# A change to a kernel

A Trainium2 kernel in Tile. Each change is traced through the code before it is run; then its result is given, and at the end why.

## The inputs

From the reference program:

~~~python
D_MODEL = 1024
BATCH = 1
SEQ = 256
DEPTH = 2
DEC_BATCH = 1
DEC_SEQ = 32
PAST_LEN = 256
CHUNK = 64
N_META = 16
WINDOW = 128
WINDOW_CHUNKS = WINDOW // CHUNK
SWA_CACHE = min(WINDOW, PAST_LEN)
ATTN_HEADS = 8
ATTN_KV_HEADS = 2
HEAD_DIM = 64
GROUP = ATTN_HEADS // ATTN_KV_HEADS
ATTN_SCALE = HEAD_DIM ** -0.5
RET_HEADS = 8
RET_DK = 64
RET_DV = 64
ATTN_WIDTH = ATTN_HEADS * HEAD_DIM
KV_WIDTH = ATTN_KV_HEADS * HEAD_DIM
RET_QK_WIDTH = RET_HEADS * RET_DK
RET_V_WIDTH = RET_HEADS * RET_DV
MIX_WIDTH = ATTN_WIDTH + RET_V_WIDTH
IN_WIDTH = ATTN_WIDTH + 2 * KV_WIDTH + 2 * RET_QK_WIDTH + 2 * RET_V_WIDTH
SPLIT_POINTS = (ATTN_WIDTH,
                ATTN_WIDTH + KV_WIDTH,
                ATTN_WIDTH + 2 * KV_WIDTH,
                ATTN_WIDTH + 2 * KV_WIDTH + RET_QK_WIDTH,
                ATTN_WIDTH + 2 * KV_WIDTH + 2 * RET_QK_WIDTH,
                ATTN_WIDTH + 2 * KV_WIDTH + 2 * RET_QK_WIDTH + RET_V_WIDTH)
D_FF = 2816
ROPE_BASE = 10000.0
def setup_inputs(seed: int = 0) -> dict:
    key = jax.random.key(seed)
    ks = jax.random.split(key, 20)
    def nrm(k, shape, scale):
        return scale * jax.random.normal(k, shape, jnp.float32)
    def gain(k, shape):
        return 1.0 + 0.1 * jax.random.normal(k, shape, jnp.float32)
    return {
        'x_prompt': nrm(ks[0], (BATCH, SEQ, D_MODEL), 1.0),
        'x_sample': nrm(ks[1], (DEC_BATCH, DEC_SEQ, D_MODEL), 1.0),
        'cache_swa_k': nrm(ks[2], (DEPTH, DEC_BATCH, SWA_CACHE, ATTN_KV_HEADS, HEAD_DIM), 1.0),
        'cache_swa_v': nrm(ks[3], (DEPTH, DEC_BATCH, SWA_CACHE, ATTN_KV_HEADS, HEAD_DIM), 1.0),
        'state_ret': nrm(ks[4], (DEPTH, DEC_BATCH, RET_HEADS, RET_DK, RET_DV), 1.0),
        'meta_tokens': nrm(ks[5], (N_META, D_MODEL), 1.0),
        'w_in': nrm(ks[6], (DEPTH, D_MODEL, IN_WIDTH), D_MODEL ** -0.5),
        'w_out': nrm(ks[7], (DEPTH, MIX_WIDTH, D_MODEL), MIX_WIDTH ** -0.5),
        'attn_sinks': nrm(ks[8], (DEPTH, ATTN_HEADS), 0.5),
        'ffn1_w_in': nrm(ks[9], (DEPTH, D_MODEL, 2 * D_FF), D_MODEL ** -0.5),
        'ffn1_w_out': nrm(ks[10], (DEPTH, D_FF, D_MODEL), D_FF ** -0.5),
        'ffn2_w_in': nrm(ks[11], (DEPTH, D_MODEL, 2 * D_FF), D_MODEL ** -0.5),
        'ffn2_w_out': nrm(ks[12], (DEPTH, D_FF, D_MODEL), D_FF ** -0.5),
        'norm_ffn1_pre': gain(ks[13], (DEPTH, D_MODEL)),
        'norm_ffn1_post': gain(ks[14], (DEPTH, D_MODEL)),
        'norm_mix_pre': gain(ks[15], (DEPTH, D_MODEL)),
        'norm_mix_post': gain(ks[16], (DEPTH, D_MODEL)),
        'norm_ffn2_pre': gain(ks[17], (DEPTH, D_MODEL)),
        'norm_ffn2_post': gain(ks[18], (DEPTH, D_MODEL)),
        'final_norm': gain(ks[19], (D_MODEL,)),
    }
def setup_inputs(seed=0):
    import zlib
    import numpy as np
    out = dict(_drawn_inputs(seed))
    spreads = {}
    factors = {'attn_sinks': 8.0}
    for name, (base, spread) in spreads.items():
        noise = np.random.default_rng([zlib.crc32(name.encode()), seed]).standard_normal(out[name].shape)
        drawn = base * np.exp(spread * noise) if base else spread * noise
        out[name] = __import__('jax').numpy.asarray(drawn.astype(out[name].dtype))
    for name, factor in factors.items():
        out[name] = (out[name] * factor).astype(out[name].dtype)
    return out
~~~

## The kernel

This version passes the check below. Parts that the changes do not touch are left out, as marked.

~~~python
from contextlib import ExitStack
import numpy as np
import concourse.bass as bass
import concourse.tile as tile
from concourse import mybir
from concourse._compat import with_exitstack
F32 = mybir.dt.float32
F32R = mybir.dt.float32r
ACTF = mybir.ActivationFunctionType
ALU = mybir.AluOpType
AXX = mybir.AxisListType.X
P = 128
DM = 1024
KD = DM // P
DEPTH = 2
NMETA = 16
SEQ = 256
DEC = 32
CH = 64
N = NMETA + SEQ + DEC
SA = NMETA + SEQ
DFF = 2816
KF = DFF // P
INW = 2816
H = 8
HD = 64
TEND = SEQ + CH
EPS = 1e-6
TT = ((0, 128), (128, 128), (256, 48))
C_RK, C_RQ, C_RV, C_Q, C_K, C_G = 1280, 768, 1792, 0, 512, 2304
WIN = {1: (0, 80), 2: (0, 144), 3: (16, 208), 4: (80, 272)}
VP = {"E": (0, 80), "F": (80, 144), "G": (16, 144), "I": (144, 272), "S": (272, 304)}
PIECES = {1: (("E", 80),), 2: (("E", 80), ("F", 64)), 3: (("G", 128), ("I", 64)), 4: (("F", 64), ("I", 128))}
BUFS = 10
AHEAD = 8
RAWS = 4
def shape_tables():
    pos = np.concatenate([np.arange(CH - NMETA, TEND), np.arange(DEC)]).astype(np.float64)
    f = 10000.0 ** (-np.arange(HD // 2, dtype=np.float64) / (HD // 2))
    fr = np.tile(f, 4)
# ... lines 41 to 49 left out
    same = ((key >= 256) & (key < SA) & (qi < SA)) | ((key >= SA) & (qi >= SA))
# ... lines 51 to 70 left out
def tile_hybrid_step(ctx, tc, I, O):
    nc = tc.nc
    PE, ACT, DVE, POOL, SP = nc.tensor, nc.scalar, nc.vector, nc.gpsimd, nc.sync
    const = ctx.enter_context(tc.tile_pool(name="const", bufs=1))
    wp = ctx.enter_context(tc.tile_pool(name="wp", bufs=1))
    ap = ctx.enter_context(tc.tile_pool(name="ap", bufs=1))
    ps = ctx.enter_context(tc.tile_pool(name="ps", bufs=8, space=bass.MemoryType.PSUM))
    ctx.enter_context(tc.manual_schedule())
    def bank():
        return ps.tile([P, 512], F32, tag="bk", name="bk")
    chunks = []
    def ch_ffn_in(w):
        v = w.rearrange("(k p) (s c) -> p k s c", p=P, s=2)
        for g in range(KF // 2):
            for kk in range(KD // 2):
                chunks.append((v[:, 2 * kk:2 * kk + 2, :, g * 256:(g + 1) * 256], dict(k=2, s=2)))
    def ch_cols(w, c0, nk):
        v = w.rearrange("(k p) c -> p k c", p=P)
        for kk in range(nk // 2):
            chunks.append((v[:, 2 * kk:2 * kk + 2, c0:c0 + 512], dict(k=2)))
    def ch_pair(w, c0):
        v = w.rearrange("(k p) c -> p k c", p=P)
        for kk in range(KD // 4):
            chunks.append((v[:, 4 * kk:4 * kk + 4, c0:c0 + 256], dict(k=4)))
    def ch_qkv(w):
        v = w[:, 0:1024].rearrange("(k p) (s c) -> p k s c", p=P, s=2)
        for kk in range(KD // 2):
            chunks.append((v[:, 2 * kk:2 * kk + 2, :, 0:256], dict(k=2, s=2)))
    for l in range(DEPTH):
        ch_ffn_in(I["ffn1_w_in"][l])
        ch_cols(I["ffn1_w_out"][l], 0, KF)
        ch_cols(I["ffn1_w_out"][l], 512, KF)
        ch_qkv(I["w_in"][l])
        for c0 in (C_Q + 256, C_RK, C_RQ, C_RV, C_RK + 256, C_RQ + 256, C_RV + 256, C_G, C_G + 256):
            ch_pair(I["w_in"][l], c0)
        ch_cols(I["w_out"][l], 0, KD)
        ch_cols(I["w_out"][l], 512, KD)
        ch_ffn_in(I["ffn2_w_in"][l])
        ch_cols(I["ffn2_w_out"][l], 0, KF)
        ch_cols(I["ffn2_w_out"][l], 512, KF)
    raws, split = {}, {}
    st = {"dma": 0, "split": 0, "use": 0, "free": 0, "cap": 1 << 30, "ramp": 0}
    def load_to(c):
        while st["dma"] < min(c, len(chunks)):
            src, dims = chunks[st["dma"]]
            r = wp.tile([P, 1024], F32, tag="raw", bufs=RAWS, name="raw")
            if "s" in dims:
                v = r.rearrange("p (k s c) -> p k s c", **dims)
                for s in range(2):
                    SP.dma_start(out=v[:, :, s], in_=src[:, :, s])
            else:
                SP.dma_start(out=r.rearrange("p (k c) -> p k c", **dims), in_=src)
            raws[st["dma"]] = r
            st["dma"] += 1
    def split_one():
# ... lines 126 to 128 left out
        hi = wp.tile([P, 512], F32R, tag="hi", bufs=BUFS, name="hi")
        lo = wp.tile([P, 512], F32R, tag="lo", bufs=BUFS, name="lo")
        ACT.activation(out=hi, in_=r, func=ACTF.Copy)
        DVE.tensor_tensor(out=lo, in0=r, in1=hi.bitcast(F32), op=ALU.subtract)
# ... lines 133 to 137 left out
    def advance(most=2):
        while most and st["split"] < min(st["free"] + AHEAD, 2 * len(chunks)) and st["split"] < st["cap"]:
            split_one()
            most -= 1
    def piece():
        i = st["use"]
        st["use"] += 1
        while st["split"] <= i:
            split_one()
        return split.pop(i)
# ... lines 148 to 150 left out
    A, R = threads["a"], threads["r"]
    def tick(ns):
        clock[0] += ns
        advance()
        while later and later[0][0] <= clock[0]:
            later.pop(0)[1]()
        for nm, q in threads.items():
            if q and clock[0] >= q[0][1]:
                q.pop(0)[0]()
    def flush():
        while later:
            later.pop(0)[1]()
        while threads["a"] or threads["r"]:
            for q in threads.values():
                if q:
                    q.pop(0)[0]()
    def mm3(out, w, c, xh, xl, first, last):
        hi, lo = w
        a, b = hi[:, c * P:(c + 1) * P], lo[:, c * P:(c + 1) * P]
        PE.matmul(out=out, lhsT=a, rhs=xh, start=first, stop=False)
        PE.matmul(out=out, lhsT=b, rhs=xh, start=False, stop=False)
        PE.matmul(out=out, lhsT=a, rhs=xl, start=False, stop=last)
    def group4(nk, xh, xl, n, order, done):
        bk = [bank() for _ in range(4)]
        for k in range(nk - 2):
            w = piece()
            for m in range(4):
                mm3(bk[m][:, :n], w, m, xh(k), xl(k), k == 0, False)
            st["free"] += 1
            tick(1550)
        ws = [piece() for _ in range(2)]
        for i, m in enumerate(order):
            for j in range(2):
                k = nk - 2 + j
                mm3(bk[m][:, :n], ws[j], m, xh(k), xl(k), k == 0, k == nk - 1)
            done(m, bk)
            if i == 3:
                st["free"] += 2
            tick(775)
        return bk
    def group2(xh, xl, n, done):
        bk = [bank() for _ in range(2)]
# ... lines 193 to 206 left out
    def cload(name, shape, eng=ACT):
        t = const.tile(shape, F32, name="c_" + name)
        eng.dma_start(out=t, in_=I[name])
        return t
    ident = cload("ident", [P, P])
    x = ap.tile([P, KD, N], F32, tag="x", name="x")
    gcol = const.tile([P, 96], F32, name="gcol")
    ones = const.tile([P, P], F32, name="ones")
    DVE.memset(ones, 1.0)
    epst = const.tile([P, 1], F32, name="epst")
    DVE.memset(epst, EPS)
    with tc.tile_pool(name="xin", bufs=1, reuse_waits="tile") as xin:
        xtok = [xin.tile([P, DM], F32, name=f"xt{t}") for t in range(3)]
        gr = xin.tile([16, P], F32, name="gr")
# ... lines 221 to 228 left out
        for _ in range(12):
            PE.matmul(out=warm[:, 0:P], lhsT=ones, rhs=ones, start=True, stop=True)
        def x_in(hf):
            for t, (t0, tn) in enumerate(TT):
                b = bank()
                for k in range(4):
                    PE.transpose(out=b[:, k * P:k * P + tn], in_=xtok[t][0:tn, (4 * hf + k) * P:(4 * hf + k + 1) * P],
                                 identity=ident[0:tn, 0:tn])
                src = b.rearrange("p (k t) -> p k t", k=4)[:, :, 0:tn]
                dst = x[:, 4 * hf:4 * hf + 4, t0:t0 + tn]
                if t == 1:
                    ACT.activation(out=dst, in_=src, func=ACTF.Copy)
                else:
                    DVE.tensor_copy(dst, src)
        x_in(0)
        gb = bank()
        PE.transpose(out=gb[:, 0:16], in_=gr, identity=ident[0:16, 0:16])
        DVE.tensor_copy(gcol[:, 0:16], gb[:, 0:16])
        split_one()
        x_in(1)
    def gain(i, l, k):
        c = 16 * i + 8 * l + k
        return gcol[:, c:c + 1]
    rot = const.tile([P, 2, N], F32, name="rot")
    kdec = const.tile([P, 4, H], F32, name="kdec")
    gqt = const.tile([P, 4, DEC], F32, name="gqt")
    fint = const.tile([P, 8], F32, name="fint")
    blk = const.tile([P, P], F32, name="blk")
    sinkp = const.tile([P, DEPTH, 4], F32, name="sinkp")
    sinks = const.tile([P, DEPTH, 2], F32, name="sinks")
    sinkm = const.tile([P, 2], F32, name="sinkm")
    nsinkp = const.tile([P, DEPTH, 4], F32, name="nsinkp")
    nsinks = const.tile([P, DEPTH, 2], F32, name="nsinks")
    nsinkm = const.tile([P, 2], F32, name="nsinkm")
    sk = I["attn_sinks"]
    def sink_ap(off, dims):
        return bass.AP(tensor=sk.tensor, offset=off, ap=dims)
    gr5 = const.tile([80, P], F32, name="gr5")
    def late_gains():
        gb = bank()
        PE.transpose(out=gb[:, 0:80], in_=gr5, identity=ident[0:80, 0:80])
        DVE.tensor_copy(gcol[:, 16:96], gb[:, 0:80])
        for i in (1, 5):
            DVE.tensor_scalar(out=gcol[:, 16 * i:16 * i + 16], in0=gcol[:, 16 * i:16 * i + 16], scalar1=0.5,
                              scalar2=None, op0=ALU.mult)
# ... lines 274 to 285 left out
                POOL.dma_start(out=O["sample_swa_" + nm][l, 0, 0:P - DEC], in_=I["cache_swa_" + nm][l, 0, DEC:P])
        for a, b in ((nsinkp, sinkp), (nsinks, sinks), (nsinkm[0:64], sinkm[0:64])):
            POOL.tensor_scalar(out=a, in0=b, scalar1=-1.0, scalar2=None, op0=ALU.mult)
    def new_act():
        return [ap.tile([P, 4, N], F32R, tag="act", bufs=4, name="act") for _ in range(4)]
    def act_hi(k, ua, pre):
        ACT.activation(out=ua[k // 4][:, k % 4, T0:], in_=x[:, k, T0:], func=ACTF.Copy, scale=gain(*pre, k))
    def act_lo(k, ua, pre):
        DVE.scalar_tensor_tensor(out=ua[2 + k // 4][:, k % 4, T0:], in0=x[:, k, T0:], scalar=gain(*pre, k),
                                 in1=ua[k // 4][:, k % 4, T0:].bitcast(F32), op0=ALU.mult, op1=ALU.subtract)
    def stat_sq(k, acc):
        sq = ap.tile([P, N], F32, tag="sq", bufs=2, name="sq")
        ACT.activation(out=sq[:, T0:], in_=x[:, k, T0:], func=ACTF.Square)
        if k == 0:
            POOL.tensor_copy(acc[:, T0:], sq[:, T0:])
        else:
            POOL.tensor_tensor(out=acc[:, T0:], in0=acc[:, T0:], in1=sq[:, T0:], op=ALU.add)
    def small(name, tag=None, bufs=1):
        return ap.tile([P, N], F32, tag=tag or name, bufs=bufs, name=name)
    def pre_norm(pre, prev):
        ua = new_act()
        acc = small("acc")
        rb = small("rb")
        for k in range(KD + 1):
            if k < KD:
                if prev:
                    prev.step(k)
                act_hi(k, ua, pre)
            if k:
                act_lo(k - 1, ua, pre)
                stat_sq(k - 1, acc)
            if prev is None:
                split_one()
        st["cap"] = st["use"] + 14
        def stats():
            b = bank()
            PE.matmul(out=b[:, T0:N], lhsT=ones, rhs=acc[:, T0:], start=True, stop=True)
            sd = small("sd")
            if prev is None:
                ACT.activation(out=sd[:, T0:], in_=b[:, T0:N], func=ACTF.Sqrt, scale=1.0 / DM, bias=epst)
            else:
                DVE.scalar_tensor_tensor(out=sd[:, T0:], in0=b[:, T0:N], scalar=1.0 / DM, in1=prev.se[:, T0:], op0=ALU.mult,
                                         op1=ALU.add)
                ACT.activation(out=sd[:, T0:], in_=sd[:, T0:], func=ACTF.Sqrt)
            DVE.reciprocal(out=rb[:, T0:], in_=sd[:, T0:])
            st["cap"] = 1 << 30
        return (lambda k: ua[k // 4][:, k % 4, T0:]), (lambda k: ua[2 + k // 4][:, k % 4, T0:]), rb, stats
    T0 = 0
    class Post:
        def __init__(self, post):
            self.post = post
            self.yg = ap.tile([P, 4, N], F32, tag="act", bufs=4, name="yg")
            self.acc = small("acc")
            self.b2 = None
            self.last = None
        def done0(self, m, bk):
            y = bk[m][:, :N - T0]
            sq = ap.tile([P, N], F32, tag="sq", bufs=2, name="sq")
            ACT.activation(out=sq[:, T0:], in_=y, func=ACTF.Square)
            DVE.tensor_scalar(out=self.yg[:, m, T0:], in0=y, scalar1=gain(*self.post, m), scalar2=None, op0=ALU.mult)
            if m == 0:
                POOL.tensor_copy(self.acc[:, T0:], sq[:, T0:])
            else:
                POOL.tensor_tensor(out=self.acc[:, T0:], in0=self.acc[:, T0:], in1=sq[:, T0:], op=ALU.add)
        def done1(self, m, bk):
            self.bk = bk
            y = bk[m][:, :N - T0]
            sq = ap.tile([P, N], F32, tag="sq", bufs=2, name="sq")
            ACT.activation(out=sq[:, T0:], in_=y, func=ACTF.Square)
            if m < 3:
                DVE.tensor_tensor(out=self.acc[:, T0:], in0=self.acc[:, T0:], in1=sq[:, T0:], op=ALU.add)
            else:
                self.last = sq
        def finish(self):
            b = bank()
            PE.matmul(out=b[:, T0:N], lhsT=ones, rhs=self.acc[:, T0:], start=True, stop=False)
            PE.matmul(out=b[:, T0:N], lhsT=ones, rhs=self.last[:, T0:], start=False, stop=True)
            s = small("s")
            se = small("se")
            ACT.activation(out=s[:, T0:], in_=b[:, T0:N], func=ACTF.Sqrt, scale=1.0 / DM, bias=epst)
            self.s, self.se = s, se
        def step(self, k):
            if k == 0:
                for j in range(4, KD):
                    POOL.tensor_tensor(out=x[:, j, T0:], in0=x[:, j, T0:], in1=self.s[:, T0:], op=ALU.mult)
            if k < 4:
                DVE.tensor_tensor(out=x[:, k, T0:], in0=x[:, k, T0:], in1=self.s[:, T0:], op=ALU.mult)
            if k < 4:
                DVE.tensor_tensor(out=x[:, k, T0:], in0=x[:, k, T0:], in1=self.yg[:, k, T0:], op=ALU.add)
            else:
                DVE.scalar_tensor_tensor(out=x[:, k, T0:], in0=self.bk[k - 4][:, :N - T0], scalar=gain(*self.post, k),
                                         in1=x[:, k, T0:], op0=ALU.mult, op1=ALU.add)
            if k == KD - 1:
                ACT.activation(out=self.se[:, T0:], in_=self.s[:, T0:], func=ACTF.Square, scale=EPS ** 0.5)
        def unscale(self):
            rs = small("rs")
            DVE.reciprocal(out=rs[:, T0:], in_=self.s[:, T0:])
            for k in range(KD):
                POOL.tensor_tensor(out=x[:, k, T0:], in0=x[:, k, T0:], in1=rs[:, T0:], op=ALU.mult)
    def ffn(pre, post, prev, last=False):
        xh, xl, rb, stats = pre_norm(pre, prev)
        n = N - T0
        with tc.tile_pool(name="ffn", bufs=1, reuse_waits="tile") as fp:
            hh = [fp.tile([P, N], F32R, name=f"hh{j}") for j in range(KF)]
            hl = [fp.tile([P, N], F32R, name=f"hl{j}") for j in range(KF)]
# ... lines 391 to 393 left out
            def pair(g, j, bk):
                a = 2 * g + j
                tg = fp.tile([P, N], F32, tag="tg", bufs=2, name="tg")
                sg = fp.tile([P, N], F32, tag="sg", bufs=2, name="sg")
                tu = fp.tile([P, N], F32, tag="tu", bufs=2, name="tu")
                DVE.tensor_tensor(out=tg[:, T0:], in0=bk[j][:, :n], in1=rb[:, T0:], op=ALU.mult)
                ACT.activation(out=sg[:, T0:], in_=tg[:, T0:], func=ACTF.Silu)
                DVE.tensor_tensor(out=tu[:, T0:], in0=bk[2 + j][:, :n], in1=rb[:, T0:], op=ALU.mult)
                DVE.tensor_tensor(out=tu[:, T0:], in0=tu[:, T0:], in1=sg[:, T0:], op=ALU.mult)
                ACT.activation(out=hh[a][:, T0:], in_=tu[:, T0:], func=ACTF.Copy)
                DVE.tensor_tensor(out=hl[a][:, T0:], in0=tu[:, T0:], in1=hh[a][:, T0:].bitcast(F32), op=ALU.subtract)
            def done(g):
                def f(m, bk):
                    if g and m >= 2:
                        pair(g, m - 2, bk)
                return f
# ... lines 410 to 436 left out
    class Final:
        TN = 96
        def start(self, fp):
            self.fp = fp
            self.gf = fp.tile([P, DM], F32, name="gf")
            SP.dma_start(out=self.gf, in_=bass.AP(tensor=I["final_norm"].tensor, offset=0, ap=[[0, P], [1, DM]]))
            self.xt = fp.tile([P, 3, DM], F32, name="xtm")
            self.xg = fp.tile([P, 3, DM], F32, name="xgm")
            self.sq = fp.tile([P, DM], F32, name="sqm")
            self.sm = fp.tile([P, 5, 4], F32, name="smm")
            self.tb = {}
        def tok(self, t):
            return slice(NMETA + self.TN * t, NMETA + self.TN * t + self.TN)
        def x_in(self, t, hf):
            b = bank()
            for k in range(4):
                PE.transpose(out=b[0:self.TN, k * P:(k + 1) * P], in_=x[:, 4 * hf + k, self.tok(t)], identity=ident)
            ACT.activation(out=self.xt[0:self.TN, t, hf * 512:hf * 512 + 512], in_=b[0:self.TN], func=ACTF.Copy)
        def y_in(self):
            for t in range(3):
                self.tb[t, 0] = bank()
                for k in range(4):
                    PE.transpose(out=self.tb[t, 0][0:self.TN, k * P:(k + 1) * P], in_=self.p.yg[:, k, self.tok(t)],
                                 identity=ident)
            self.yg2 = ap.tile([P, 4, N], F32, tag="act", bufs=4, name="yg2")
        def tr(self, m):
            for t in range(3):
                if m == 0:
                    self.tb[t, 1] = bank()
                PE.transpose(out=self.tb[t, 1][0:self.TN, m * P:(m + 1) * P], in_=self.yg2[:, m, self.tok(t)], identity=ident)
        def done1(self, m, bk):
            y = bk[m][:, :N - T0]
            DVE.tensor_scalar(out=self.yg2[:, m, T0:], in0=y, scalar1=gain(*self.p.post, 4 + m), scalar2=None, op0=ALU.mult)
            self.p.done1(m, bk)
            if m:
                self.tr(m - 1)
        def finish(self):
            n, sm, p = self.TN, self.sm, self.p
            sb = bank()
            for i, a in enumerate((p.acc, p.last)):
                for t in range(3):
                    PE.matmul(out=sb[0:n, 4 * i + t:4 * i + t + 1], lhsT=a[:, self.tok(t)], rhs=ones[:, 0:1], start=True,
                              stop=True)
            self.tr(3)
            v, s, q, w, r2 = (sm[0:n, i, 0:3] for i in range(5))
            DVE.tensor_copy(s, sb[0:n, 0:3])
            DVE.tensor_tensor(out=v, in0=sb[0:n, 4:7], in1=s, op=ALU.add)
            ACT.activation(out=v, in_=v, func=ACTF.Sqrt, scale=1.0 / DM, bias=epst[0:n])
            DVE.reciprocal(out=v, in_=v)
            for t in range(3):
                for hf in range(2):
                    xs = self.xt[0:n, t, hf * 512:hf * 512 + 512]
                    DVE.scalar_tensor_tensor(out=xs, in0=self.tb[t, hf][0:n], scalar=v[:, t:t + 1], in1=xs, op0=ALU.mult,
                                             op1=ALU.add)
                xt = self.xt[0:n, t]
                ACT.activation(out=self.sq[0:n], in_=xt, func=ACTF.Square, accum_out=w[:, t:t + 1])
                ACT.activation(out=r2[:, t:t + 1], in_=w[:, t:t + 1], func=ACTF.Sqrt, scale=1.0 / DM, bias=epst[0:n])
                if t == 1:
                    POOL.tensor_tensor(out=self.xg[0:n, t], in0=xt, in1=self.gf[0:n], op=ALU.mult)
            for t in range(3):
                xt, xg = self.xt[0:n, t], self.xg[0:n, t]
                DVE.reciprocal(out=r2[:, t:t + 1], in_=r2[:, t:t + 1])
                if t == 1:
                    ACT.activation(out=xg, in_=xg, func=ACTF.Copy, scale=r2[:, t:t + 1])
                else:
                    DVE.scalar_tensor_tensor(out=xg, in0=xt, scalar=r2[:, t:t + 1], in1=self.gf[0:n], op0=ALU.mult,
# ... lines 503 to 510 left out
    def mixer(l, prev):
        nonlocal T0
        lastl = l == DEPTH - 1
        xh, xl, rb, stats = pre_norm((2, l), prev)
        with tc.tile_pool(name="mix", bufs=1, reuse_waits="tile") as mp:
            def tl(name, shape, dt=F32, tag=None, bufs=1):
                return mp.tile(shape, dt, tag=tag or name, bufs=bufs, name=name)
# ... lines 518 to 533 left out
            if not lastl:
                qm = tl("qm", [P, 2, 2, 2, NMETA])
                POOL.memset(qm, 0.0)
            at = [tl(f"at{i}", [P, 496]) for i in range(3)]
            for a in at:
                POOL.memset(a[:, SA:N], 0.0)
            kr = tl("kr", [P, 4, N])
            vt = tl("vt", [P, 3, 4 * P])
            qg = tl("qg", [P, 4, 2, DEC])
            cr = tl("cr", [P, 2, N])
            kd = tl("kd", [P, 2, N])
            kc = tl("kc", [P, 2, P])
            vpc = {nm: tl("vp" + nm, [P, P]) for nm in VP}
            mh = [tl("mh0", [P, 4, N], F32R), None]
            ml = [tl("ml0", [P, 4, N], F32R), None]
            stt = tl("stt", [P, 2, 4, HD])
            ia = nsinkp[:, l], nsinks[:, l]
            sinkP, sinkS = sinkp[:, l], sinks[:, l]
            def rot_tables():
                POOL.tensor_tensor(out=cr, in0=rot, in1=rb.rearrange("p (o t) -> p o t", o=1).to_broadcast([P, 2, N]),
                                  op=ALU.mult)
            def rotate(bk, i, dst):
# ... lines 556 to 562 left out
                for q in range(4):
                    o = q ^ 1
                    SP.dma_start(out=t3[32 * q:32 * q + 32], in_=t2[32 * o:32 * o + 32])
                def add():
                    if dst is kr:
                        POOL.tensor_tensor(out=kr[:, 2 * i:2 * i + 2], in0=t1, in1=t3, op=ALU.add)
                    else:
                        for par in range(2):
                            s = slice(64 * par, 64 * par + 64)
                            POOL.tensor_tensor(out=qr[s, 2 * i:2 * i + 2, par], in0=t1[s], in1=t3[s], op=ALU.add)
                return add
            held = {}
            def done_rot(i, dst):
                def f(m, bk):
                    if m == 1:
                        later.append((clock[0] + 3100, rotate(bk, i, dst)))
                return f
            def k_state(p):
                c = {}
                def tr():
                    b = bank()
                    for t, o in enumerate((0, P, N - P)):
                        PE.transpose(out=b[:, t * P:(t + 1) * P], in_=kr[:, p, o:o + P], identity=ident)
                    k2 = tl("k2", [P, 4, P])
                    c["k2"] = k2
                    v4 = lambda a: a.rearrange("p t (h d) -> p t h d", h=2)
                    src = b[:, 0:3 * P].rearrange("p (t c) -> p t c", t=3)
                    def kx(i0, i1):
                        return kdec[:, i0:i1, 2 * p:2 * p + 2].rearrange("p t (h o) -> p t h o", o=1).to_broadcast(
                            [P, i1 - i0, 2, HD])
                    DVE.tensor_tensor(out=v4(k2[:, 0:3]), in0=v4(src), in1=kx(0, 3), op=ALU.mult)
                    DVE.tensor_tensor(out=v4(k2[:, 3:4]), in0=v4(src[:, 2:3]), in1=kx(3, 4), op=ALU.mult)
                def mm():
                    b = bank()
                    k2 = c["k2"]
                    for t in range(3):
                        PE.matmul(out=b[:, 0:P], lhsT=k2[:, t], rhs=vt[:, t, p * P:(p + 1) * P], start=t == 0, stop=t == 2)
                    PE.matmul(out=b[:, P:2 * P], lhsT=k2[:, 3], rhs=vt[:, 2, p * P:(p + 1) * P], start=True, stop=True)
                    for par in range(2):
                        s = slice(64 * par, 64 * par + 64)
                        DVE.tensor_copy(stt[s, 0, p], b[s, 64 * par:64 * par + 64])
                        DVE.scalar_tensor_tensor(out=stt[s, 1, p], in0=s0[s, p], scalar=fint[s, 4 + p:5 + p],
                                                 in1=b[s, P + 64 * par:P + 64 * par + 64], op0=ALU.mult, op1=ALU.add)
# ... lines 606 to 625 left out
                    def tr():
                        b = bank()
                        for t, o in enumerate((0, P, N - P)):
                            PE.transpose(out=b[:, t * P:(t + 1) * P], in_=zr[:, o:o + P], identity=ident)
                        ACT.activation(out=vt[:, :, p * P:(p + 1) * P],
                                       in_=b[:, 0:3 * P].rearrange("p (t c) -> p t c", t=3), func=ACTF.Copy)
# ... lines 632 to 635 left out
            def ret_scores(h):
                p, par = divmod(h, 2)
                b = bank()
                q = qr[:, p, par]
                PE.matmul(out=b[:, 0:SA], lhsT=kr[:, p, 0:P], rhs=q[:, 0:SA], start=True, stop=True)
                PE.matmul(out=b[:, SA:320], lhsT=kr[:, p, N - P:N], rhs=q[:, 256:N], start=True, stop=True)
                PE.matmul(out=b[:, 320:464], lhsT=kr[:, p, P:2 * P], rhs=q[:, P:SA], start=True, stop=True)
                a = at[h % 3]
                DVE.tensor_tensor(out=a[:, 0:SA], in0=b[:, 0:SA], in1=dec[:, h, 48:320], op=ALU.mult)
                DVE.tensor_tensor(out=a[:, N:496], in0=b[:, SA:464], in1=dec[:, h, 0:192], op=ALU.mult)
# ... lines 646 to 661 left out
                def g():
                    pr = slice(2 * i, 2 * i + 2)
                    DVE.tensor_tensor(out=qg[:, pr], in0=qr[:, pr, :, SA:N],
                                      in1=gqt[:, pr].rearrange("p q (o t) -> p q o t", o=1).to_broadcast([P, 2, 2, DEC]),
                                      op=ALU.mult)
                    ret_scores(4 * i)
# ... lines 668 to 681 left out
            def norm_sq(p):
                nsq[p] = ap.tile([P, N], F32, tag="sq", bufs=2, name="sq")
                ACT.activation(out=nsq[p], in_=osb[:, p], func=ACTF.Square)
            def norm(p):
                o, sq = osb[:, p], nsq.pop(p)
                b = bank()
                PE.matmul(out=b[:, 0:N], lhsT=blk, rhs=sq, start=True, stop=True)
                sd = tl("gsd", [P, N], bufs=2)
                ACT.activation(out=sd, in_=b[:, 0:N], func=ACTF.Sqrt, scale=1.0 / HD, bias=epst)
                DVE.reciprocal(out=sd, in_=sd)
                POOL.tensor_tensor(out=o, in0=o, in1=sd, op=ALU.mult)
            def done_kv(m, bk):
                if m == 0:
                    y = bk[0]
                    zk = tl("zk", [P, N])
                    DVE.tensor_tensor(out=zk, in0=y[:, :N], in1=rb, op=ALU.mult)
                    for g in range(2):
                        s = slice(64 * g, 64 * g + 64)
                        DVE.tensor_tensor(out=kd[s, g], in0=y[s, :N], in1=rb[s], op=ALU.mult)
                        o = slice(64 - 64 * g, 128 - 64 * g)
                        SP.dma_start(out=kd[o, g], in_=kd[s, g])
                    def tr():
                        b = bank()
                        PE.transpose(out=b[:, 0:P], in_=zk[:, 144:272], identity=ident)
                        PE.transpose(out=b[0:DEC, P:2 * P], in_=zk[:, SA:N], identity=ident)
                        for g in range(2):
                            PE.transpose(out=b[:, (2 + g) * P:(3 + g) * P], in_=ck[:, g].rearrange("p a d -> p (a d)"),
                                         identity=ident)
                        kt = tl("kt", [P, 2, P])
                        ACT.activation(out=kt[:, 0], in_=b[:, 0:P], func=ACTF.Copy)
                        ACT.activation(out=kt[0:DEC, 1], in_=b[0:DEC, P:2 * P], func=ACTF.Copy)
                        ACT.activation(out=kc, in_=b[:, 2 * P:4 * P].rearrange("p (g c) -> p g c", g=2), func=ACTF.Copy)
                        POOL.dma_start(out=O["prompt_swa_k"][l, 0].rearrange("t g d -> t (g d)"), in_=kt[:, 0])
                        POOL.dma_start(out=O["sample_swa_k"][l, 0, P - DEC:P].rearrange("t g d -> t (g d)"), in_=kt[0:DEC, 1])
                    A.append((tr, clock[0] + 4600))
                else:
                    zv = tl("zv", [P, N])
                    DVE.tensor_tensor(out=zv, in0=bk[1][:, :N], in1=rb, op=ALU.mult)
                    def tr():
                        b = bank()
                        b2 = bank()
                        dsts = [(b if i < 4 else b2)[0:e - a, (i % 4) * P:(i % 4 + 1) * P]
                                for i, (a, e) in enumerate(VP.values())]
                        for (a, e), dst in zip(VP.values(), dsts):
                            PE.transpose(out=dst, in_=zv[:, a:e], identity=ident)
                        for i, (nm, dst) in enumerate(zip(VP, dsts)):
                            a, e = VP[nm]
                            ACT.activation(out=vpc[nm][0:e - a], in_=dst, func=ACTF.Copy)
                        POOL.dma_start(out=O["prompt_swa_v"][l, 0].rearrange("t g d -> t (g d)"), in_=vpc["I"])
                        POOL.dma_start(out=O["sample_swa_v"][l, 0, P - DEC:P].rearrange("t g d -> t (g d)"), in_=vpc["S"][0:DEC])
                    A.append((tr, clock[0] + 5400))
            def done_q(g):
                def f(m, bk):
                    y = bk[m]
                    for par in range(2):
                        s = slice(64 * par, 64 * par + 64)
                        DVE.tensor_tensor(out=qb[s, g, m, :, par], in0=y[s, NMETA:SA].rearrange("p (c t) -> p c t", c=4),
                                          in1=rb[s, NMETA:SA].rearrange("p (c t) -> p c t", c=4), op=ALU.mult)
                        DVE.tensor_tensor(out=qs[s, g, par, m], in0=y[s, SA:N], in1=rb[s, SA:N], op=ALU.mult)
                        if qm is not None:
                            DVE.tensor_tensor(out=qm[s, g, par, m], in0=y[s, 0:NMETA], in1=rb[s, 0:NMETA], op=ALU.mult)
                    if m == 1:
                        queue_attn(g)
# ... lines 745 to 757 left out
                def norm():
                    DVE.tensor_tensor(out=dn, in0=dn, in1=es, op=ALU.add)
                    DVE.reciprocal(out=rd, in_=dn)
                    ACT.activation(out=pt[r, 0, 0:nk], in_=pt[r, 0, 0:nk], func=ACTF.Copy, scale=rd[:, 0:1])
                    DVE.tensor_scalar(out=pt[r, 1, 0:nk], in0=pt[r, 1, 0:nk], scalar1=rd[:, 1:2], scalar2=None, op0=ALU.mult)
                return pt, norm
            def attn_unit(g, c, obk):
# ... lines 765 to 767 left out
                def scores():
                    b = bank()
                    v = b.rearrange("p (j n) -> p j n", j=2)
                    for j in range(2):
                        PE.matmul(out=v[:, j, 0:nk], lhsT=qb[:, g, j, c - 1].rearrange("p a t -> p (a t)"), rhs=kd[:, g, k0:k1],
                                  start=True, stop=True)
                    e["pt"], e["norm"] = softmax(v[:, :, 0:nk], P, nk, 2, sinkP[:, 2 * g:2 * g + 2], ia[0][:, 2 * g:2 * g + 2])
                def trans():
# ... lines 776 to 783 left out
                    for i, (nm, n) in enumerate(PIECES[c]):
# ... lines 785 to 787 left out
                        else:
                            ACT.activation(out=pT[0:n, i], in_=src, func=ACTF.Copy)
                    e["pT"] = pT
                def pv():
                    if c == 1:
                        obk.append(bank())
                    ob = obk[0].rearrange("p (j t) -> p j t", j=2)
                    np_ = len(PIECES[c])
# ... lines 796 to 798 left out
                                      lhsT=vpc[nm][0:n, g * HD:g * HD + HD],
                                      rhs=e["pT"][0:n, i, :, 64 * par:64 * par + 64], start=i == 0, stop=i == np_ - 1)
                    if c == 4:
                        dh, dl = mh[0][:, 2 * g:2 * g + 2, NMETA:SA], ml[0][:, 2 * g:2 * g + 2, NMETA:SA]
                        ACT.activation(out=dh, in_=ob, func=ACTF.Copy)
                        DVE.tensor_tensor(out=dl, in0=ob, in1=dh.bitcast(F32), op=ALU.subtract)
                return scores, trans, pv, lambda: e["norm"]()
            def side_unit(q, n, t0, sink, nsink, meta):
                e = {}
                rows = 4 * n
                nk = NMETA if meta else P + DEC
                def scores():
                    b = bank()
                    v = b.rearrange("p (g n) -> p g n", g=2)
                    for g in range(2):
                        w = q[:, g].rearrange("p a b t -> p (a b t)")
                        if meta:
                            PE.matmul(out=v[0:rows, g, 0:nk], lhsT=w, rhs=kd[:, g, 0:NMETA], start=True, stop=True)
                        else:
                            PE.matmul(out=v[0:rows, g, 0:P], lhsT=w, rhs=kc[:, g], start=True, stop=True)
                            PE.matmul(out=v[0:rows, g, P:nk], lhsT=w, rhs=kd[:, g, SA:N], start=True, stop=True)
                    e["pt"], e["norm"] = softmax(v[0:rows, :, 0:nk], rows, nk, 2, sink, nsink)
                def trans():
                    b = bank()
                    pT = tl("pT", [P, 2, 2, P], bufs=2)
                    pcs = ((0, NMETA),) if meta else ((0, P), (P, DEC))
                    for i, (o, m) in enumerate(pcs):
                        for g in range(2):
                            PE.transpose(out=b[0:m, (2 * i + g) * P:(2 * i + g) * P + rows], in_=e["pt"][0:rows, g, o:o + m],
                                         identity=ident[0:rows, 0:rows])
                    for i, (o, m) in enumerate(pcs):
                        DVE.tensor_copy(pT[0:m, i, :, 0:rows],
                                        b[0:m, 2 * i * P:(2 * i + 2) * P].rearrange("p (g t) -> p g t", g=2)[:, :, 0:rows])
                    e["pT"], e["pcs"] = pT, pcs
                def pv():
                    ob = bank()[:, 0:4 * n].rearrange("p (j t) -> p j t", j=4)
                    pcs = e["pcs"]
                    for g in range(2):
# ... lines 837 to 840 left out
                                          lhsT=src[0:m, g * HD:g * HD + HD],
                                          rhs=e["pT"][0:m, i, g, 2 * n * par:2 * n * par + 2 * n], start=i == 0,
                                          stop=i == len(pcs) - 1)
                    dh, dl = mh[0][:, :, t0:t0 + n], ml[0][:, :, t0:t0 + n]
                    ACT.activation(out=dh, in_=ob, func=ACTF.Copy)
                    DVE.tensor_tensor(out=dl, in0=ob, in1=dh.bitcast(F32), op=ALU.subtract)
                return scores, trans, pv, lambda: e["norm"]()
            def queue_attn(g):
                obk = []
                us = [attn_unit(g, c, obk) for c in (1, 2, 3, 4)]
                if g == 1:
                    us.append(side_unit(qs, DEC, SA, sinkS, ia[1], False))
                    if qm is not None:
                        us.append(side_unit(qm, NMETA, 0, sinkm[0:64], nsinkm[0:64], True))
                n = len(us)
                t = clock[0] + (3000 if g else 13000)
                for i in range(n + 3):
                    if i < n:
                        A.append((lambda i=i: (us[i][0](), us[i - 1][3]() if i else None), t))
                    elif i == n:
                        us[n - 1][3]() if False else A.append((us[n - 1][3], t))
# ... lines 862 to 866 left out
            def done_g(i):
                def f(m, bk):
                    if m == 0:
                        zgs.append(tl("zg", [P, 2, N], tag="t1", bufs=2))
                    DVE.tensor_tensor(out=zgs[i][:, m, T0:], in0=bk[m][:, :N - T0], in1=rb[:, T0:], op=ALU.mult)
                return f
            def gate_out():
                mh[1] = ap.tile([P, 4, N], F32R, tag="act", bufs=4, name="act")
                ml[1] = ap.tile([P, 4, N], F32R, tag="act", bufs=4, name="act")
                for p in range(4):
                    zg, o = zgs[p // 2][:, p % 2, T0:], osb[:, p, T0:]
                    ACT.activation(out=zg, in_=zg, func=ACTF.Silu)
                    DVE.tensor_tensor(out=o, in0=o, in1=zg, op=ALU.mult)
                    ACT.activation(out=mh[1][:, p, T0:], in_=o, func=ACTF.Copy)
                    DVE.tensor_tensor(out=ml[1][:, p, T0:], in0=o, in1=mh[1][:, p, T0:].bitcast(F32), op=ALU.subtract)
            first = group4(KD, xh, xl, N, (2, 3, 0, 1), lambda m, bk: None)
            stats()
            done_kv(0, first[2:])
            done_kv(1, first[2:])
# ... lines 886 to 897 left out
            if lastl:
                T0 = NMETA
            n = N - T0
            group2(xh, xl, n, done_g(0))
            group2(xh, xl, n, done_g(1))
            flush()
            gate_out()
            p = Post((3, l))
            ox, lx = (lambda k: mh[k // 4][:, k % 4, T0:]), (lambda k: ml[k // 4][:, k % 4, T0:])
            group4(KD, ox, lx, n, range(4), p.done0)
            ACT.preload_act_table(ACTF.Sqrt)
            group4(KD, ox, lx, n, range(4), p.done1)
            p.finish()
        return p
    prev = None
    for l in range(DEPTH):
# ... lines 914 to 916 left out
_INS = ["x_prompt", "x_sample", "cache_swa_k", "cache_swa_v", "state_ret", "meta_tokens", "w_in", "w_out", "attn_sinks",
        "ffn1_w_in", "ffn1_w_out", "ffn2_w_in", "ffn2_w_out", "norm_ffn1_pre", "norm_ffn1_post", "norm_mix_pre",
        "norm_mix_post", "norm_ffn2_pre", "norm_ffn2_post", "final_norm"]
_OUTS = [("y_prompt", (1, 256, 1024)), ("y_sample", (1, 32, 1024)), ("prompt_swa_k", (2, 1, 128, 2, 64)),
         ("prompt_swa_v", (2, 1, 128, 2, 64)), ("prompt_ret", (2, 1, 8, 64, 64)), ("sample_swa_k", (2, 1, 128, 2, 64)),
         ("sample_swa_v", (2, 1, 128, 2, 64)), ("sample_ret", (2, 1, 8, 64, 64))]
def kernel(**inputs):
# ... lines 924 to 927 left out
    arrays, I, O = {}, {}, {}
    given = {name: np.ascontiguousarray(inputs[name]) for name in _INS}
    given.update(shape_tables())
    for name, a in given.items():
        arrays[f"in_{name}_dram"] = a
        I[name] = nc.dram_tensor(f"in_{name}_dram", a.shape, mybir.dt.from_np(a.dtype), kind="ExternalInput").ap()
    for i, (name, shape) in enumerate(_OUTS):
        O[name] = nc.dram_tensor(f"out_{i}_dram", shape, F32, kind="ExternalOutput").ap()
# ... lines 936 to 940 left out
~~~

## The check

Each version is built for the chip and then run in the instruction-level simulator with its race detector on. The run must end, and the outputs must be finite and agree with the reference within bounds. A version can fail by a data race, a semaphore race, a deadlock, NaN or inf, wrong values, a read of memory that it has not written, or a refusal by the build. The simulator fills memory that was never written with NaN and refuses most reads of bytes that still belong to an earlier tile. Tile gives a tile its slot at its first write; tiles of one tag take their slots in the order in which the code first writes them, while other ready work may be reordered; a deadlock over slots is found when the kernel is built.

## Change 1, to the kernel above

~~~diff
--- before.py
+++ after.py
@@ -98,16 +98,16 @@
             chunks.append((v[:, 2 * kk:2 * kk + 2, :, 0:256], dict(k=2, s=2)))
     for l in range(DEPTH):
         ch_ffn_in(I["ffn1_w_in"][l])
+        ch_cols(I["ffn1_w_out"][l], 512, KF)
         ch_cols(I["ffn1_w_out"][l], 0, KF)
-        ch_cols(I["ffn1_w_out"][l], 512, KF)
         ch_qkv(I["w_in"][l])
         for c0 in (C_Q + 256, C_RK, C_RQ, C_RV, C_RK + 256, C_RQ + 256, C_RV + 256, C_G, C_G + 256):
             ch_pair(I["w_in"][l], c0)
+        ch_cols(I["w_out"][l], 512, KD)
         ch_cols(I["w_out"][l], 0, KD)
-        ch_cols(I["w_out"][l], 512, KD)
         ch_ffn_in(I["ffn2_w_in"][l])
+        ch_cols(I["ffn2_w_out"][l], 512, KF)
         ch_cols(I["ffn2_w_out"][l], 0, KF)
-        ch_cols(I["ffn2_w_out"][l], 512, KF)
     raws, split = {}, {}
     st = {"dma": 0, "split": 0, "use": 0, "free": 0, "cap": 1 << 30, "ramp": 0}
     def load_to(c):
@@ -286,13 +286,13 @@
                 POOL.dma_start(out=O["sample_swa_" + nm][l, 0, 0:P - DEC], in_=I["cache_swa_" + nm][l, 0, DEC:P])
         for a, b in ((nsinkp, sinkp), (nsinks, sinks), (nsinkm[0:64], sinkm[0:64])):
             POOL.tensor_scalar(out=a, in0=b, scalar1=-1.0, scalar2=None, op0=ALU.mult)
-    def new_act():
-        return [ap.tile([P, 4, N], F32R, tag="act", bufs=4, name="act") for _ in range(4)]
+    def acts(n, dt=F32R):
+        return [ap.tile([P, N], dt, tag="act", bufs=2 * KD, name="act") for _ in range(n)]
     def act_hi(k, ua, pre):
-        ACT.activation(out=ua[k // 4][:, k % 4, T0:], in_=x[:, k, T0:], func=ACTF.Copy, scale=gain(*pre, k))
+        ACT.activation(out=ua[k][:, T0:], in_=x[:, k, T0:], func=ACTF.Copy, scale=gain(*pre, k))
     def act_lo(k, ua, pre):
-        DVE.scalar_tensor_tensor(out=ua[2 + k // 4][:, k % 4, T0:], in0=x[:, k, T0:], scalar=gain(*pre, k),
-                                 in1=ua[k // 4][:, k % 4, T0:].bitcast(F32), op0=ALU.mult, op1=ALU.subtract)
+        DVE.scalar_tensor_tensor(out=ua[KD + k][:, T0:], in0=x[:, k, T0:], scalar=gain(*pre, k),
+                                 in1=ua[k][:, T0:].bitcast(F32), op0=ALU.mult, op1=ALU.subtract)
     def stat_sq(k, acc):
         sq = ap.tile([P, N], F32, tag="sq", bufs=2, name="sq")
         ACT.activation(out=sq[:, T0:], in_=x[:, k, T0:], func=ACTF.Square)
@@ -303,7 +303,7 @@
     def small(name, tag=None, bufs=1):
         return ap.tile([P, N], F32, tag=tag or name, bufs=bufs, name=name)
     def pre_norm(pre, prev):
-        ua = new_act()
+        ua = acts(2 * KD)
         acc = small("acc")
         rb = small("rb")
         for k in range(KD + 1):
@@ -329,12 +329,12 @@
                 ACT.activation(out=sd[:, T0:], in_=sd[:, T0:], func=ACTF.Sqrt)
             DVE.reciprocal(out=rb[:, T0:], in_=sd[:, T0:])
             st["cap"] = 1 << 30
-        return (lambda k: ua[k // 4][:, k % 4, T0:]), (lambda k: ua[2 + k // 4][:, k % 4, T0:]), rb, stats
+        return (lambda k: ua[k][:, T0:]), (lambda k: ua[KD + k][:, T0:]), rb, stats
     T0 = 0
     class Post:
         def __init__(self, post):
             self.post = post
-            self.yg = ap.tile([P, 4, N], F32, tag="act", bufs=4, name="yg")
+            self.yg = acts(4, F32)
             self.acc = small("acc")
             self.b2 = None
             self.last = None
@@ -342,7 +342,7 @@
             y = bk[m][:, :N - T0]
             sq = ap.tile([P, N], F32, tag="sq", bufs=2, name="sq")
             ACT.activation(out=sq[:, T0:], in_=y, func=ACTF.Square)
-            DVE.tensor_scalar(out=self.yg[:, m, T0:], in0=y, scalar1=gain(*self.post, m), scalar2=None, op0=ALU.mult)
+            DVE.tensor_scalar(out=self.yg[m][:, T0:], in0=y, scalar1=gain(*self.post, 4 + m), scalar2=None, op0=ALU.mult)
             if m == 0:
                 POOL.tensor_copy(self.acc[:, T0:], sq[:, T0:])
             else:
@@ -370,11 +370,10 @@
                     POOL.tensor_tensor(out=x[:, j, T0:], in0=x[:, j, T0:], in1=self.s[:, T0:], op=ALU.mult)
             if k < 4:
                 DVE.tensor_tensor(out=x[:, k, T0:], in0=x[:, k, T0:], in1=self.s[:, T0:], op=ALU.mult)
-            if k < 4:
-                DVE.tensor_tensor(out=x[:, k, T0:], in0=x[:, k, T0:], in1=self.yg[:, k, T0:], op=ALU.add)
+                DVE.scalar_tensor_tensor(out=x[:, k, T0:], in0=self.bk[k][:, :N - T0], scalar=gain(*self.post, k),
+                                         in1=x[:, k, T0:], op0=ALU.mult, op1=ALU.add)
             else:
-                DVE.scalar_tensor_tensor(out=x[:, k, T0:], in0=self.bk[k - 4][:, :N - T0], scalar=gain(*self.post, k),
-                                         in1=x[:, k, T0:], op0=ALU.mult, op1=ALU.add)
+                DVE.tensor_tensor(out=x[:, k, T0:], in0=x[:, k, T0:], in1=self.yg[k - 4][:, T0:], op=ALU.add)
             if k == KD - 1:
                 ACT.activation(out=self.se[:, T0:], in_=self.s[:, T0:], func=ACTF.Square, scale=EPS ** 0.5)
         def unscale(self):
@@ -454,19 +453,19 @@
             ACT.activation(out=self.xt[0:self.TN, t, hf * 512:hf * 512 + 512], in_=b[0:self.TN], func=ACTF.Copy)
         def y_in(self):
             for t in range(3):
-                self.tb[t, 0] = bank()
+                self.tb[t, 1] = bank()
                 for k in range(4):
-                    PE.transpose(out=self.tb[t, 0][0:self.TN, k * P:(k + 1) * P], in_=self.p.yg[:, k, self.tok(t)],
+                    PE.transpose(out=self.tb[t, 1][0:self.TN, k * P:(k + 1) * P], in_=self.p.yg[k][:, self.tok(t)],
                                  identity=ident)
-            self.yg2 = ap.tile([P, 4, N], F32, tag="act", bufs=4, name="yg2")
+            self.yg2 = acts(4, F32)
         def tr(self, m):
             for t in range(3):
                 if m == 0:
-                    self.tb[t, 1] = bank()
-                PE.transpose(out=self.tb[t, 1][0:self.TN, m * P:(m + 1) * P], in_=self.yg2[:, m, self.tok(t)], identity=ident)
+                    self.tb[t, 0] = bank()
+                PE.transpose(out=self.tb[t, 0][0:self.TN, m * P:(m + 1) * P], in_=self.yg2[m][:, self.tok(t)], identity=ident)
         def done1(self, m, bk):
             y = bk[m][:, :N - T0]
-            DVE.tensor_scalar(out=self.yg2[:, m, T0:], in0=y, scalar1=gain(*self.p.post, 4 + m), scalar2=None, op0=ALU.mult)
+            DVE.tensor_scalar(out=self.yg2[m][:, T0:], in0=y, scalar1=gain(*self.p.post, m), scalar2=None, op0=ALU.mult)
             self.p.done1(m, bk)
             if m:
                 self.tr(m - 1)
@@ -484,7 +483,7 @@
             ACT.activation(out=v, in_=v, func=ACTF.Sqrt, scale=1.0 / DM, bias=epst[0:n])
             DVE.reciprocal(out=v, in_=v)
             for t in range(3):
-                for hf in range(2):
+                for hf in (1, 0):
                     xs = self.xt[0:n, t, hf * 512:hf * 512 + 512]
                     DVE.scalar_tensor_tensor(out=xs, in0=self.tb[t, hf][0:n], scalar=v[:, t:t + 1], in1=xs, op0=ALU.mult,
                                              op1=ALU.add)
@@ -544,8 +543,8 @@
             kd = tl("kd", [P, 2, N])
             kc = tl("kc", [P, 2, P])
             vpc = {nm: tl("vp" + nm, [P, P]) for nm in VP}
-            mh = [tl("mh0", [P, 4, N], F32R), None]
-            ml = [tl("ml0", [P, 4, N], F32R), None]
+            ah, al = tl("ah", [P, 4, N], F32R), tl("al", [P, 4, N], F32R)
+            mh, ml = [ah[:, k] for k in range(4)], [al[:, k] for k in range(4)]
             stt = tl("stt", [P, 2, 4, HD])
             ia = nsinkp[:, l], nsinks[:, l]
             sinkP, sinkS = sinkp[:, l], sinks[:, l]
@@ -799,7 +798,7 @@
                                       lhsT=vpc[nm][0:n, g * HD:g * HD + HD],
                                       rhs=e["pT"][0:n, i, :, 64 * par:64 * par + 64], start=i == 0, stop=i == np_ - 1)
                     if c == 4:
-                        dh, dl = mh[0][:, 2 * g:2 * g + 2, NMETA:SA], ml[0][:, 2 * g:2 * g + 2, NMETA:SA]
+                        dh, dl = ah[:, 2 * g:2 * g + 2, NMETA:SA], al[:, 2 * g:2 * g + 2, NMETA:SA]
                         ACT.activation(out=dh, in_=ob, func=ACTF.Copy)
                         DVE.tensor_tensor(out=dl, in0=ob, in1=dh.bitcast(F32), op=ALU.subtract)
                 return scores, trans, pv, lambda: e["norm"]()
@@ -841,7 +840,7 @@
                                           lhsT=src[0:m, g * HD:g * HD + HD],
                                           rhs=e["pT"][0:m, i, g, 2 * n * par:2 * n * par + 2 * n], start=i == 0,
                                           stop=i == len(pcs) - 1)
-                    dh, dl = mh[0][:, :, t0:t0 + n], ml[0][:, :, t0:t0 + n]
+                    dh, dl = ah[:, :, t0:t0 + n], al[:, :, t0:t0 + n]
                     ACT.activation(out=dh, in_=ob, func=ACTF.Copy)
                     DVE.tensor_tensor(out=dl, in0=ob, in1=dh.bitcast(F32), op=ALU.subtract)
                 return scores, trans, pv, lambda: e["norm"]()
@@ -871,14 +870,14 @@
                     DVE.tensor_tensor(out=zgs[i][:, m, T0:], in0=bk[m][:, :N - T0], in1=rb[:, T0:], op=ALU.mult)
                 return f
             def gate_out():
-                mh[1] = ap.tile([P, 4, N], F32R, tag="act", bufs=4, name="act")
-                ml[1] = ap.tile([P, 4, N], F32R, tag="act", bufs=4, name="act")
+                mh.extend(acts(4))
+                ml.extend(acts(4))
                 for p in range(4):
                     zg, o = zgs[p // 2][:, p % 2, T0:], osb[:, p, T0:]
                     ACT.activation(out=zg, in_=zg, func=ACTF.Silu)
                     DVE.tensor_tensor(out=o, in0=o, in1=zg, op=ALU.mult)
-                    ACT.activation(out=mh[1][:, p, T0:], in_=o, func=ACTF.Copy)
-                    DVE.tensor_tensor(out=ml[1][:, p, T0:], in0=o, in1=mh[1][:, p, T0:].bitcast(F32), op=ALU.subtract)
+                    ACT.activation(out=mh[4 + p][:, T0:], in_=o, func=ACTF.Copy)
+                    DVE.tensor_tensor(out=ml[4 + p][:, T0:], in0=o, in1=mh[4 + p][:, T0:].bitcast(F32), op=ALU.subtract)
             first = group4(KD, xh, xl, N, (2, 3, 0, 1), lambda m, bk: None)
             stats()
             done_kv(0, first[2:])
@@ -903,7 +902,7 @@
             flush()
             gate_out()
             p = Post((3, l))
-            ox, lx = (lambda k: mh[k // 4][:, k % 4, T0:]), (lambda k: ml[k // 4][:, k % 4, T0:])
+            ox, lx = (lambda k: mh[k][:, T0:]), (lambda k: ml[k][:, T0:])
             group4(KD, ox, lx, n, range(4), p.done0)
             ACT.preload_act_table(ACTF.Sqrt)
             group4(KD, ox, lx, n, range(4), p.done1)
~~~

### Trace

**Step 1. Hunks in order.**
- Chunk list: for `ffn1_w_out`, `w_out` and `ffn2_w_out`, columns 512..1023 are now queued before 0..511.
- `new_act` becomes `acts(n, dt)`: tag "act" goes from 4 slots of [P,4,N] to 16 of [P,N]. `act_hi`/`act_lo` index `ua[k]` and `ua[KD + k]`.
- `pre_norm` takes `acts(16)`, and its returned lambdas follow.
- `Post`: `yg` is four tiles, and `done0` uses gain `4 + m`.
- `step`: k<4 reads PSUM `self.bk[k]`, k>=4 reads `yg[k - 4]`.
- `Final`: `y_in` fills `tb[t,1]`, `tr` fills `tb[t,0]`, `done1` uses gain `m`, and `finish` walks hf as (1, 0).
- Mixer: `ah`, `al` replace `mh0`, `ml0`. `mh`, `ml` are lists of four views, extended by four tiles each in `gate_out`. `ox`/`lx` index them by k.

**Step 2. Are the column halves consistent?** `piece()` takes pieces in chunk order, so the first output `group4` now gets columns 512..1023 and the second 0..511. In the first, m=0..3 is x row block 4..7. `done0` scales by `gain(*self.post, 4 + m)`, giving 4..7. In `step`, k=4 adds `yg[0]` and k=7 adds `yg[3]`. The second group leaves its banks in `self.bk`; k=0 reads `self.bk[0]` with gain 0, and k=3 reads bank 3 with gain 3. All three output matrices are swapped and all use the same `Post` convention in the printed code. The remaining `ffn` body is partly left out, so its call lines are not visible. The row order of `w_out` (the k dimension) is untouched: k 0..3 is attention, 4..7 retention. The halves agree.

**Step 3. Is x multiplied by s exactly once?** `step(0)` issues POOL multiplies for j=4..7. DVE multiplies k=0..3, now in the same `if k < 4` as the PSUM add. For k>=4 only the add remains on DVE, after POOL's product through x. The order is a tracked dependency on x. Once per block holds. The statistics sum squares over all eight blocks, and `acc` plus `last` does not care which half comes first.

**Step 4. Operand legality.** The new k<4 instruction has `in0` in PSUM and `in1` in SBUF. The PSUM page of the Trainium skill allows a VectorE instruction at most one tensor input from PSUM; that is met. The k>=4 add has two SBUF inputs, both starting at partition 0. POOL still touches only x, `s`, `acc` and `sq`, none in PSUM.

**Step 5. Bytes of tag "act".** Before: 4 × 4 × 304 × 4 = 19456 bytes per partition. Now: 16 × 304 × 4 = 19456. One tile is 1216 bytes, 38 × 32, so padding to 32 adds nothing. `ah` and `al` are 4864 bytes each like `mh0` and `ml0`. No growth.

**Step 6. Can the 16 slots deadlock in `pre_norm` with `prev`?** Four `yg` tiles are live at entry. The order of first writes is hi0, hi1, lo0, hi2, lo1, hi3, lo2, hi4, lo3, hi5, lo4, hi6, lo5, hi7, lo6, lo7. Up to k=3, seven tiles are written: 7 + 4 = 11 of 16. At k=4 `step(4)` reads `yg[0]` before hi4; after lo3 nine are written with `yg[1..3]` left: 12. At k=6, thirteen with `yg[3]`: 14. `step(7)` reads `yg[3]` before hi7, so the last three tiles fit: 16 with none over.
Under strict rotation instead, for mixer to FFN: 16 `ua`, 8 from `gate_out`, 4 `yg`, then the new 16. The thirteenth new tile, lo5, follows `yg[0]`, read at `step(4)`; the sixteenth, lo7, follows `yg[3]`, read at `step(7)`. Both reads are issued earlier on DVE. The eight middle ones follow `mh`/`ml` tiles whose last readers are output matmuls issued before `finish`. For FFN to mixer, 16 `ua` and 4 `yg` precede: tiles 13 to 16 again follow `yg[0..3]`. No cycle.

**Step 7. `gate_out` and `Post` slots.** All 16 slots hold the mixer's `ua` until the last `group2`. `gate_out` comes after both `group2` calls and `flush()`, so every reader of `ua` is issued already. Its eight tiles are first written as mh4, ml4, mh5, ml5 and so on, each freed by completed matmuls. `Post` then adds four: 12 live, 16 available. The write order differs from the `acts(4)` call order, but a slot is given at first write, so that is harmless.

**Step 8. Do the views in `mh` exist before reading?** `ah[:, k]` is [P,N], and `mh[k][:, T0:]` slices it. `attn_unit` writes `ah`, `al` on NMETA..SA for pairs 2g, 2g+1, g=0,1. `side_unit` writes SA..N, and 0..NMETA when `qm` is present. In the last layer `qm` is not made by the printed lines and columns 0..16 stay unwritten, but `T0 = NMETA` is set before the lambdas evaluate, so they are not read. `mh` is extended before `ox(4)` is evaluated. `gate_out` writes `mh[4 + p][:, T0:]`, the same range the matmul reads. Closed.

**Step 9. Final layer.** `y_in` transposes `yg[k]`, columns 512.., into `tb[t,1]`; `finish` adds `tb[t,1]` to `xt` columns 512..1023. `tr` places `yg2[m]` with gain m in `tb[t,0]`, added to columns 0..511. `tok(0)` starts at 16 and `tok(2)` ends at 304, inside what is written with T0=16. Slots: four `yg` and four `yg2`. `done1(m)` writes `yg2[m]` before `tr(m)`; `tr(3)` is in `finish`. The hf loop finishes both halves before the Square reads `xt`, so its order is immaterial.

**Step 10. PSUM banks.** `y_in` holds 3, the second group 4: 7 of 8. At m=1 `tr(0)` needs 3: one free plus bk[0] and bk[1], whose readers are already issued. `sb` then takes bk[2] or bk[3]. For a normal `Post`, the four `self.bk` banks plus the `finish` bank make 5, and the banks are now released at steps 0..3 rather than 4..7, earlier for the next group. No new wait.

**Step 11. Weighing.** No step left a fault. The riskiest access is the first write of the last `ua` tiles while `yg` still holds slots; `step(7)` reading `yg[3]` before hi7 closes it. The residual risk is in the unprinted parts of `ffn`. The forecast is that the version passes.

Verdict before the run: it passes the check (chance of passing: 90 in 100).

### Result

The version passed the check.

## Why change 1 passed

A near version deadlocked:

~~~text
DeadlockException: Deadlock detected!
Tile act_2915 (needed by I-2954, InstTensorScalarPtr from kernel.py::294) is waiting for a slot of tag 'act' (without tag= or offset=, a tile's tag is its name) of pool 'ap' (bufs=4); all of that tag's slots are held by act_2912, act_2913, act_2914, yg_2115.
Tile raw_3052 (needed by I-3053, InstDMACopy from kernel.py::122) is waiting for a slot of tag 'raw' (without tag= or offset=, a tile's tag is its name) of pool 'wp' (bufs=4); all of that tag's slots are held by raw_2790, raw_2824, raw_2858, raw_2903.
If the tiles on a line above must be live at the same time, raise bufs= for their tag or give some of them another tag.
[cut]
~~~

From that version to this one (the hunks that bear on the fault; 6 others are left out):

~~~diff
--- before.py
+++ after.py
@@ -287,11 +287,11 @@
         for a, b in ((nsinkp, sinkp), (nsinks, sinks), (nsinkm[0:64], sinkm[0:64])):
             POOL.tensor_scalar(out=a, in0=b, scalar1=-1.0, scalar2=None, op0=ALU.mult)
-    def new_act():
-        return [ap.tile([P, 4, N], F32R, tag="act", bufs=4, name="act") for _ in range(4)]
+    def acts(n, dt=F32R):
+        return [ap.tile([P, N], dt, tag="act", bufs=2 * KD, name="act") for _ in range(n)]
     def act_hi(k, ua, pre):
-        ACT.activation(out=ua[k // 4][:, k % 4, T0:], in_=x[:, k, T0:], func=ACTF.Copy, scale=gain(*pre, k))
+        ACT.activation(out=ua[k][:, T0:], in_=x[:, k, T0:], func=ACTF.Copy, scale=gain(*pre, k))
     def act_lo(k, ua, pre):
-        DVE.scalar_tensor_tensor(out=ua[2 + k // 4][:, k % 4, T0:], in0=x[:, k, T0:], scalar=gain(*pre, k),
-                                 in1=ua[k // 4][:, k % 4, T0:].bitcast(F32), op0=ALU.mult, op1=ALU.subtract)
+        DVE.scalar_tensor_tensor(out=ua[KD + k][:, T0:], in0=x[:, k, T0:], scalar=gain(*pre, k),
+                                 in1=ua[k][:, T0:].bitcast(F32), op0=ALU.mult, op1=ALU.subtract)
     def stat_sq(k, acc):
         sq = ap.tile([P, N], F32, tag="sq", bufs=2, name="sq")
@@ -304,5 +304,5 @@
         return ap.tile([P, N], F32, tag=tag or name, bufs=bufs, name=name)
     def pre_norm(pre, prev):
-        ua = new_act()
+        ua = acts(2 * KD)
         acc = small("acc")
         rb = small("rb")
@@ -330,10 +330,10 @@
             DVE.reciprocal(out=rb[:, T0:], in_=sd[:, T0:])
             st["cap"] = 1 << 30
-        return (lambda k: ua[k // 4][:, k % 4, T0:]), (lambda k: ua[2 + k // 4][:, k % 4, T0:]), rb, stats
+        return (lambda k: ua[k][:, T0:]), (lambda k: ua[KD + k][:, T0:]), rb, stats
     T0 = 0
     class Post:
         def __init__(self, post):
             self.post = post
-            self.yg = ap.tile([P, 4, N], F32, tag="act", bufs=4, name="yg")
+            self.yg = acts(4, F32)
             self.acc = small("acc")
             self.b2 = None
@@ -343,5 +343,5 @@
             sq = ap.tile([P, N], F32, tag="sq", bufs=2, name="sq")
             ACT.activation(out=sq[:, T0:], in_=y, func=ACTF.Square)
-            DVE.tensor_scalar(out=self.yg[:, m, T0:], in0=y, scalar1=gain(*self.post, 4 + m), scalar2=None, op0=ALU.mult)
+            DVE.tensor_scalar(out=self.yg[m][:, T0:], in0=y, scalar1=gain(*self.post, 4 + m), scalar2=None, op0=ALU.mult)
             if m == 0:
                 POOL.tensor_copy(self.acc[:, T0:], sq[:, T0:])
@@ -374,5 +374,5 @@
                                          in1=x[:, k, T0:], op0=ALU.mult, op1=ALU.add)
             else:
-                DVE.tensor_tensor(out=x[:, k, T0:], in0=x[:, k, T0:], in1=self.yg[:, k - 4, T0:], op=ALU.add)
+                DVE.tensor_tensor(out=x[:, k, T0:], in0=x[:, k, T0:], in1=self.yg[k - 4][:, T0:], op=ALU.add)
             if k == KD - 1:
                 ACT.activation(out=self.se[:, T0:], in_=self.s[:, T0:], func=ACTF.Square, scale=EPS ** 0.5)
~~~

The place most at risk is `pre_norm` with a `prev`: once the halves are swapped, `yg` is read only at `step(4)` to `step(7)`.

The near version already read it there (`self.yg[:, k - 4, T0:]`), but `yg` and the new `act` tiles were each [P, 4, N] with `bufs=4`. Its `act` tiles are first written by hi0, lo0, hi4 and lo4. With `yg` still held, the first three fill the four slots, and `act_lo(4)`, run in trip k=5 after `step(5)`, needs a fifth. That fits the message: `act_2915`, needed by an `InstTensorScalarPtr`, with slots held by `act_2912`, `act_2913`, `act_2914` and `yg_2115`. The pair follows from the code: `step(6)` and `step(7)`, the last readers of `yg`, are issued behind that write on DVE. The waiting `raw` tile is likely downstream.

The passing version splits each tile in four with `bufs=2 * KD`, so `yg[k - 4]` frees one slot per step. Held slots are 12, 13, 14 and 15 after trips 4 to 7, then 16 with lo7. The kernel before the change was safe because it read `yg` at k < 4, ahead of lo4.

The deciding rule, from the message and the slot rule of the check, is that a tile's first write waits for a free slot of its tag.

The trace in hindsight. Step 6 decided it: the first-write order and counts of 12, 14 and 16 recount correctly, and its rotation case places lo5 to lo7 behind `yg` correctly. Step 4 is false in "POOL still touches only x, `s`, `acc` and `sq`": in `Post`, `unscale` also reads `rs`, and elsewhere POOL handles `kr`, `cr`, `qr` and others. No such operand printed is in PSUM, so the point stands.

Steps 2, 8, 9 and 10 partly rest on left-out lines of `ffn`, `attn_unit`, `side_unit` and the final path. The pass settles the doubt about `ffn` for this build and simulator run; a chip was not run.

To carry over. When a change moves the reads of a held tile later in a loop whose new tiles share its tag, write out the first writes against the held tile's last read, slot by slot. Splitting a wide tile into separately released tiles of the same total bytes can remove the cycle.
